# A change to a kernel

A Trainium2 kernel in Tile. Each change is traced through the code before it is run; then its result is given, and at the end why.

## The inputs

From the reference program:

~~~python
D_MODEL = 1024
BATCH = 1
SEQ = 512
DEPTH = 2
GRID_W = 64
CTX_LEN = 256
HEAD_DIM = 64
NA_HEADS = 8
NA_WIDTH = NA_HEADS * HEAD_DIM
WIN_R = 8
WIN_C = 16
GQA_Q_HEADS = 8
GQA_KV_HEADS = 2
GQA_GROUP = GQA_Q_HEADS // GQA_KV_HEADS
GQA_WIDTH = GQA_Q_HEADS * HEAD_DIM
GQA_KV_WIDTH = GQA_KV_HEADS * HEAD_DIM
Q_BLOCK = 128
ROPE_THETA = 10000.0
ROT_AXIS = HEAD_DIM // 2
EPS = 1e-6
SPLIT_SIZES = (NA_WIDTH, NA_WIDTH, GQA_KV_WIDTH, GQA_KV_WIDTH,
               NA_WIDTH, GQA_WIDTH, NA_WIDTH, GQA_WIDTH, D_MODEL, D_MODEL)
KV_COLS = 2 * NA_WIDTH + 2 * GQA_KV_WIDTH
IN_COLS = sum(SPLIT_SIZES)
kernel_name = "hybrid_na_gqa_prefix_dit"
_drawn_inputs = setup_inputs
def setup_inputs(seed: int = 0) -> dict:
    key = jax.random.key(seed)
    ks = jax.random.split(key, 16)
    f32 = jnp.float32
    nrm = lambda k, shape, s: jax.random.normal(k, shape, f32) * s
    return {
        "x": nrm(ks[0], (BATCH, SEQ, D_MODEL), 1.0),
        "c": nrm(ks[1], (BATCH, D_MODEL), 1.0),
        "ctx": nrm(ks[2], (BATCH, CTX_LEN, D_MODEL), 1.0),
        "c_ctx": nrm(ks[3], (D_MODEL,), 1.0),
        "w_ada": nrm(ks[4], (DEPTH, D_MODEL, 3 * D_MODEL), D_MODEL ** -0.5),
        "b_ada": nrm(ks[5], (DEPTH, 3 * D_MODEL), 0.02),
        "norm_g": 1.0 + nrm(ks[6], (DEPTH, D_MODEL), 0.05),
        "w_in": nrm(ks[7], (DEPTH, D_MODEL, IN_COLS), D_MODEL ** -0.5),
        "q_norm_a": 1.0 + nrm(ks[8], (DEPTH, HEAD_DIM), 0.05),
        "k_norm_a": 1.0 + nrm(ks[9], (DEPTH, HEAD_DIM), 0.05),
        "q_norm_b": 1.0 + nrm(ks[10], (DEPTH, HEAD_DIM), 0.05),
        "k_norm_b": 1.0 + nrm(ks[11], (DEPTH, HEAD_DIM), 0.05),
        "rpb": nrm(ks[12], (DEPTH, NA_HEADS, 2 * WIN_R - 1, 2 * WIN_C - 1), 0.1),
        "w_o_a": nrm(ks[13], (DEPTH, NA_WIDTH, D_MODEL), NA_WIDTH ** -0.5),
        "w_o_b": nrm(ks[14], (DEPTH, GQA_WIDTH, D_MODEL), GQA_WIDTH ** -0.5),
        "w_out": nrm(ks[15], (DEPTH, D_MODEL, D_MODEL), D_MODEL ** -0.5),
    }
def setup_inputs(seed=0):
    import zlib
    import numpy as np
    out = dict(_drawn_inputs(seed))
    spreads = {}
    factors = {'b_ada': 3.645,
     'norm_g': 3.98,
     'q_norm_a': 8.0,
     'k_norm_a': 8.0,
     'q_norm_b': 8.0,
     'k_norm_b': 8.0,
     'rpb': 8.0}
    for name, (base, spread) in spreads.items():
        noise = np.random.default_rng([zlib.crc32(name.encode()), seed]).standard_normal(out[name].shape)
        drawn = base * np.exp(spread * noise) if base else spread * noise
        out[name] = __import__('jax').numpy.asarray(drawn.astype(out[name].dtype))
    for name, factor in factors.items():
        out[name] = (out[name] * factor).astype(out[name].dtype)
    return out
~~~

## The kernel

This version passes the check below. Parts that the changes do not touch are left out, as marked.

~~~python
from contextlib import ExitStack
import concourse.bass as bass
import concourse.tile as tile
from concourse import mybir
from concourse._compat import with_exitstack
F32 = mybir.dt.float32
F32R = mybir.dt.float32r
AF = mybir.ActivationFunctionType
ALU = mybir.AluOpType
AX = mybir.AxisListType.X
DM = 1024
NLAT = 512
NCTX = 256
NTOK = NLAT + NCTX
HD = 64
GRID_W = 64
ROWS = 8
KT = DM // 128
EPS = 1e-6
NEG = -1.0e30
NP_NA = 7
# ... lines 22 to 27 stand in the diff
    return ap.bitcast(F32R)
def F(ap):
    return ap.bitcast(F32)
@with_exitstack
def hybrid_kernel(es: ExitStack, tc, x, ctx, cvec, w_ada, b_ada, small, gvec, w_in, w_o_a, w_o_b, w_out,
                  bias_int, bias_edge, rope, ident_d, out):
    nc = tc.nc
    V, S, G, T = nc.vector, nc.scalar, nc.gpsimd, nc.tensor
    cp = es.enter_context(tc.tile_pool(name="cp", bufs=1))
    bigp = es.enter_context(tc.tile_pool(name="bigp", bufs=9))
    wp = es.enter_context(tc.tile_pool(name="wp", bufs=8))
    sp = es.enter_context(tc.tile_pool(name="sp", bufs=3))
    drp = es.enter_context(tc.tile_pool(name="drp", bufs=1, space=bass.MemoryType.DRAM))
    uid = [0]
    def nm(s):
        uid[0] += 1
        return f"{s}_{uid[0]}"
    def big(name):
        return bigp.tile([128, 3072], F32, tag="big", name=nm(name))
# ... lines 47 to 49 left out
        if "es" in pm:
            pm["es"].close()
        pm["es"] = ExitStack()
        for kind, (bufs, cols) in kinds.items():
            pool = tc.tile_pool(name=nm("ps" + kind), bufs=bufs, space=bass.MemoryType.PSUM, reuse_waits="tile")
            pm[kind] = (pm["es"].enter_context(pool), cols)
    def psw(n=512, kind="w"):
        pool, cols = pm[kind]
        return pool.tile([128, cols], F32, tag=kind, name=nm("ps" + kind))[:, :n]
    x0, ctx0 = x[0], ctx[0]
    x_lat = x0.rearrange("(r c) d -> c r d", c=GRID_W)
# ... lines 61 to 66 stand in the diff
        return ctx0[(t - 4) * 128:(t - 3) * 128, :]
    es_n = ExitStack()
    open_ps(w=(6, 512), t=(2, 512))
    ident = cp.tile([128, 128], F32, name="ident")
    nc.sync.dma_start(ident, ident_d)
    st_es = ExitStack()
    stp = st_es.enter_context(tc.tile_pool(name="stp", bufs=1))
    crow = stp.tile([16, 128], F32, name="crow")
    nc.sync.dma_start(crow, cvec)
    stg = stp.tile([52, 128], F32, name="stg")
    nc.sync.dma_start(stg, small)
    hx0 = [[big("hx") for _ in range(2)] for _ in range(2)]
    yT = [big("yT") for _ in range(2)]
    xts0 = []
    npool = es_n.enter_context(tc.tile_pool(name="nrm", bufs=2, reuse_waits="tile"))
    def load_x(t):
        xt = npool.tile([128, DM], F32, tag="x", name=nm("x"), bufs=6)
        nc.sync.dma_start(xt, x_src(t))
        xts0.append(xt)
    for t in range(4):
        load_x(t)
    ehalf = cp.tile([128, 8], F32, name="ehalf")
    G.memset(ehalf, -0.5)
    ones = cp.tile([128, 128], F32, name="ones")
    G.memset(ones, 1.0)
    cth = stp.tile([16, 128], F32, name="cth")
    S.activation(cth, crow, AF.Tanh, scale=0.5)
    csl = stp.tile([16, 128], F32, name="csl")
    V.scalar_tensor_tensor(csl, cth, 1.0, crow, ALU.add, ALU.mult)
    V.tensor_scalar(csl, csl, 0.5, None, ALU.mult)
    scol = cp.tile([128, 8, 2], F32, name="scol")
# ... lines 98 to 100 left out
    sc4 = cp.tile([128, 8, 4], F32R, name="sc4")
    V.tensor_copy(sc4[:, :, 0:2], scol)
    V.tensor_tensor(sc4[:, :, 2:4], scol, F(sc4[:, :, 0:2]), ALU.subtract)
    gcol = cp.tile([128, 52], F32, name="gcol")
# ... lines 105 to 107 left out
    modc = cp.tile([128, 2, 2, 16], F32, name="modc")
    def raw_tile():
        return wp.tile([128, 512], F32, tag="raw", name=nm("raw"), bufs=3)
    def mod_finish(l, sums, k0, k1):
        for v in range(2):
            sh, sc = modc[:, l, v, k0:k1], modc[:, l, v, 8 + k0:8 + k1]
            V.tensor_tensor(sh, sums[:, 0, :, v], gcol[:, 16 * l + k0:16 * l + k1], ALU.add)
            V.tensor_tensor(sc, sums[:, 1, :, v], gcol[:, 16 * l + 8 + k0:16 * l + 8 + k1], ALU.add)
            V.tensor_scalar(sc, sc, 1.0, 32.0, ALU.add, ALU.mult)
            V.tensor_tensor(sc, sc, gcol[:, 32 + 8 * l + k0:32 + 8 * l + k1], ALU.mult)
    def ada_part(q, pool):
        src = w_ada[0].rearrange("r (a n) -> r a n", a=3)
        pt = psw(512, "t")
        for k in range(KT):
            w = pool.tile([128, 512], F32, tag="rawx", name=nm("rawx"), bufs=7)
            nc.sync.dma_start(w.rearrange("p (a n) -> p a n", a=2),
                              src[128 * k:128 * k + 128, 0:2, 256 * q:256 * q + 256])
            hi = wp.tile([128, 512], F32R, tag="whi", name=nm("whi"))
            S.copy(hi, w)
            lo = wp.tile([128, 512], F32R, tag="wlo", name=nm("wlo"))
            (G if k % 2 == 1 else V).tensor_tensor(lo, w, F(hi), ALU.subtract)
            T.matmul(pt[0:4], sc4[:, k, :], hi, start=k == 0, stop=False)
            T.matmul(pt[0:4], sc4[:, k, :], lo, start=False, stop=k == KT - 1)
        row = pool.tile([4, 512], F32, tag="row", name=nm("row"), bufs=1)
        S.copy(row, pt[0:4])
# ... lines 133 to 135 left out
        sums = pool.tile([128, 2, 2, 2], F32, tag="sums", name=nm("sums"))
        pv = pt.rearrange("p (a f v) -> p a f v", a=2, f=2)
        V.tensor_copy(sums, pv[:, :, :, 0:2])
        V.tensor_tensor(sums, sums, pv[:, :, :, 2:4], ALU.add)
        mod_finish(0, sums, 2 * q, 2 * q + 2)
    def ada_steps(l, col0, nv, pool, done):
        st = {}
        def step(k):
            if k == 0:
                st["a"] = [pool.tile([128, 512], F32, tag=f"acc{v}", name=nm("acc"), bufs=1) for v in range(nv)]
            w = pool.tile([128, 512], F32, tag="rawb", name=nm("rawb"), bufs=2)
            nc.sync.dma_start(w, w_ada[l, 128 * k:128 * k + 128, col0:col0 + 512])
            for v, a in enumerate(st["a"]):
                if k == 0:
                    V.tensor_scalar(a, w, scol[:, k, v:v + 1], None, ALU.mult)
                else:
                    V.scalar_tensor_tensor(a, w, scol[:, k, v:v + 1], a, ALU.mult, ALU.add)
# ... lines 153 to 162 stand in the diff
                    for f in range(4):
                        T.matmul(pt[:, 2 * f + v:2 * f + v + 1], accs[v][:, 128 * f:128 * f + 128],
                                 ones[:, 0:1], start=True, stop=True)
                f0 = 4 * (ch % 2)
                V.tensor_copy(sums[:, ch // 2, f0:f0 + 4, :], pt.rearrange("p (f v) -> p f v", v=2))
                if ch == 3:
                    mod_finish(l, sums, 0, 8)
            res += ada_steps(l, 512 * ch, 2, pool, done)
        return res
    def ada_gate(l, pool, nv):
# ... lines 173 to 175 left out
        res = []
        for ch in range(2):
            def done(accs, ch=ch):
                for v in range(nv):
                    pt = psw(512, "t")
                    T.matmul(pt, ones, accs[v], start=True, stop=True)
                    g = gv[:, v, 512 * ch:512 * ch + 512]
                    V.tensor_tensor(g, pt, brow[:, 512 * ch:512 * ch + 512], ALU.add)
                    V.tensor_scalar(g, g, 0.5, None, ALU.mult)
            res += ada_steps(l, 2048 + 512 * ch, nv, pool, done)
        return gv, res
    def rstd(ss, n, eps_n, w):
        a = sp.tile([128, 8], F32, tag="rsa", name=nm("rsa"))
        G.tensor_scalar(a[:, :w], ss, eps_n, None, ALU.add)
        b = sp.tile([128, 8], F32, tag="rsb", name=nm("rsb"))
        G.tensor_tensor(b[:, :w], a[:, :w], ehalf[:, :w], ALU.pow)
        return b[:, :w]
    def make_hx(l, t, xt, hx, pool):
        full = pool.tile([128, 8, 128], F32, tag="full", name=nm("full"), bufs=2)
        ss = sp.tile([128, 1], F32, tag="ss1", name=nm("ss1"))
        S.activation(full.rearrange("p a b -> p (a b)"), xt, AF.Square, accum_out=ss)
        rs = rstd(ss, 1, DM * EPS, 1)
        y = pool.tile([128, DM], F32, tag="y", name=nm("y"), bufs=1)
        V.tensor_scalar(y, xt, rs, None, ALU.mult)
        v = 0 if t < 4 else 1
        full = pool.tile([128, 8, 128], F32, tag="full", name=nm("full"), bufs=2)
        for h in range(2):
# ... lines 203 to 205 left out
            for k in range(4):
                kk = 4 * h + k
                S.activation(full[:, kk, :], pt[:, 128 * k:128 * k + 128], AF.Identity,
                             bias=modc[:, l, v, kk:kk + 1], scale=modc[:, l, v, 8 + kk:9 + kk])
            hi = hx[0][h].rearrange("p (k n) -> p k n", k=4)[:, :, 128 * t:128 * t + 128]
            lo = hx[1][h].rearrange("p (k n) -> p k n", k=4)[:, :, 128 * t:128 * t + 128]
            V.tensor_copy(R(hi), full[:, 4 * h:4 * h + 4, :])
            V.tensor_tensor(R(lo), full[:, 4 * h:4 * h + 4, :], hi, ALU.subtract)
    def start_y(t, pool, yT):
# ... lines 215 to 217 left out
        S.activation(junk, xt, AF.Square, accum_out=ss)
        rs = rstd(ss, 1, DM * EPS, 1)
        V.tensor_scalar(xt, xt, rs, None, ALU.mult)
        for h in range(2):
            pt = psw(512, "t")
            for k in range(4):
                T.transpose(pt[:, 128 * k:128 * k + 128], xt[:, 512 * h + 128 * k:512 * h + 128 * k + 128], ident)
            d = yT[h].rearrange("p (k n) -> p k n", k=4)[:, :, 128 * t:128 * t + 128]
            (S.copy if h else V.tensor_copy)(d, pt.rearrange("p (k n) -> p k n", k=4))
    def start_mod(k, yT, hx):
        d = yT[k // 4].rearrange("p (k n) -> p k n", k=4)[:, k % 4, :]
        for v, (n0, n1) in enumerate(((0, 512), (512, 768))):
            V.tensor_scalar(d[:, n0:n1], d[:, n0:n1], modc[:, 0, v, 8 + k:9 + k], modc[:, 0, v, k:k + 1],
                            ALU.mult, ALU.add)
# ... lines 232 to 250 stand in the diff
    def mm3(ps, lhs, rhs, first, last):
        T.matmul(ps, lhs[0], rhs[0], start=first, stop=False)
        T.matmul(ps, lhs[0], rhs[1], start=False, stop=False)
        T.matmul(ps, lhs[1], rhs[0], start=False, stop=last)
    def tok_mm(ps, w, n, a, t, k0, k1):
        for k in range(k0, k1):
            hi, lo = a(0, k), a(1, k)
            mm3(ps, (R(hi[:, 128 * t:128 * t + 128]), R(lo[:, 128 * t:128 * t + 128])),
                (w[k][0][:, :n], w[k][1][:, :n]), k == 0, k == KT - 1)
    def tok_proj(w, n, a, t, evac):
        ps = psw(n)
        tok_mm(ps, w, n, a, t, 0, KT)
        evac(t, ps)
    def chan_proj(w, f, a, n0, n1, evac):
        ps = psw(n1 - n0)
        nk = len(w)
        for k in range(nk):
            hi, lo = a(0, k), a(1, k)
            mm3(ps, (w[k][0][:, 128 * f:128 * f + 128], w[k][1][:, 128 * f:128 * f + 128]),
                (R(hi[:, n0:n1]), R(lo[:, n0:n1])), k == 0, k == nk - 1)
        evac(f, n0, n1, ps)
    hp = {}
    def run(fill, n):
        for _ in range(min(n, len(fill))):
            fill.pop(0)()
    def head_rstd(ps, nh):
        sq = hp["p"].tile([128, 512], F32, tag="sq", name=nm("sq"), bufs=2)
        S.activation(sq[:, :64 * nh], ps, AF.Square)
        ss = sp.tile([128, 8], F32, tag="ss8", name=nm("ss8"))
        V.tensor_reduce(ss[:, :nh], sq[:, :64 * nh].rearrange("p (h d) -> p h d", d=64), AX, ALU.add)
        return rstd(ss[:, :nh], nh, HD * EPS, nh)
    def mul_heads(dst, ps, rs, nh):
        V.tensor_tensor(dst.rearrange("p (h d) -> p h d", d=64),
                        ps.rearrange("p (h d) -> p h d", d=64),
                        rs.unsqueeze(2).to_broadcast([128, nh, 64]), ALU.mult)
    def to_channels(y, npair, dst, t, perm, g):
# ... lines 287 to 290 left out
        if perm and t in (0, 3):
            src = pt.rearrange("p (j s n) -> p j s n", j=npair, s=2)
            d = dst[:, :, 0:512].rearrange("p j (s n) -> p j s n", n=64)
            if t == 0:
                d = d[:, :, 0:3:2, :]
            else:
                src, d = src[:, :, ::-1, :], d[:, :, 1:8:6, :]
        else:
            c0 = 128 * t + (64 if perm and t < 4 else 0)
            src = pt.rearrange("p (j n) -> p j n", j=npair)
            d = dst[:, :, c0:c0 + 128]
        if g is None:
            S.copy(d, src)
        else:
            S.activation(d, src, AF.Copy, scale=g)
    def evac_na(dst, perm, g):
        def f(t, ps):
            rs = head_rstd(ps, 8)
            y = hp["p"].tile([128, 512], F32, tag="y", name=nm("y"), bufs=2)
            mul_heads(y, ps, rs, 8)
            to_channels(y, 4, dst, t, perm, g)
        return f
    def split_v(ps, hi, lo, hi_src=None):
        S.copy(R(hi), ps)
        V.tensor_tensor(R(lo), ps, hi, ALU.subtract)
    def evac_va(dsts):
        def f(t, ps):
            d = dsts[t // 3].rearrange("p (t n) -> p t n", t=3)[:, t % 3, :]
            d = d.rearrange("p (r q d) -> p r q d", q=4, d=64)
            s = ps.rearrange("p (r e d) -> p r e d", e=2, d=64)
            hi, lo = d[:, :, 0:4:3, :], d[:, :, 1:3, :]
            split_v(s, hi, lo)
# ... lines 323 to 331 stand in the diff
        if tb is not None:
# ... lines 333 to 339 stand in the diff
        ntok = NTOK if first else NLAT
        qt = 6 if first else 4
        a_hx = lambda part, k: hx_k(hx, part, k)
        spans = [(0, 512), (512, 768)] if first else [(0, 512)]
        W = w_in[l]
# ... lines 345 to 350 stand in the diff
            w, pss = [], [psw() for t in range(6)]
            for q in range(4):
                mid(q)
                w += load_w(W, C_AK, 512, 2, mix_lo, 2 * q)
                for t in range(6):
                    tok_mm(pss[t], w, 512, a_hx, t, 2 * q, 2 * q + 2)
            hp["p"] = bgp_es.enter_context(tc.tile_pool(name=f"cp{l}", bufs=1, reuse_waits="tile"))
# ... lines 358 to 364 stand in the diff
            for t in range(6):
                tok_proj(w, 512, a_hx, t, evac_na(kav, False, gk))
            bg = []
        per_bg = -(-len(bg) // (6 + qt))
        va = [big("va0"), big("va1")]
        w = load_w(W, C_AV, 512, KT, mix_lo)
        for t in range(6):
# ... lines 372 to 415 stand in the diff
                    if eng is None:
                        V.tensor_scalar(p[:, c0:c1], p[:, c0:c1], r[:, i:i + 1], 0.5, ALU.mult, ALU.mult)
                    else:
                        G.tensor_scalar(r[:, i:i + 1], r[:, i:i + 1], 0.5, None, ALU.mult)
                        G.tensor_tensor(p[:, c0:c1], p[:, c0:c1],
                                        r[:, i:i + 1].to_broadcast([128, c1 - c0]), ALU.mult)
            def transpose_split(blocks, n0=0, n1=512):
                pt = psw(512, "t")
                for src, c0 in blocks:
                    if c0 is None:
                        T.transpose(pt.rearrange("p (s n) -> p s n", n=64)[:, 0:8:7, :], src, ident)
                    else:
                        T.transpose(pt[:, c0:c0 + 128], src, ident)
                hi = att["p"].tile([128, 512], F32R, tag="pth", name=nm("pth"))
                lo = att["p"].tile([128, 512], F32R, tag="ptl", name=nm("ptl"))
                S.copy(hi[:, n0:n1], pt[:, n0:n1])
                V.tensor_tensor(lo[:, n0:n1], pt[:, n0:n1], F(hi[:, n0:n1]), ALU.subtract)
                return hi, lo
            def head_out(po, e, dst):
                n = dst.shape[-1]
                m, o = 64 * e, 64 * (1 - e)
                t1 = att["p"].tile([128, 512], F32, tag="ho", name=nm("ho"), bufs=1)
                S.copy(t1[m:m + 64, :n], po[o:o + 64, :n])
                V.tensor_tensor(t1[m:m + 64, :n], po[m:m + 64, :n], t1[m:m + 64, :n], ALU.add)
                G.tensor_tensor(dst, dst, t1[m:m + 64, :n], ALU.mult)
            def rows(a, half):
                return a[64 * half:64 * half + 64]
            def k_tile(e, zero):
                kh = att["p"].tile([128, 768], F32R, tag=f"kh{e}", name=nm("kh"), bufs=1)
                kl = att["p"].tile([128, 768], F32R, tag=f"kl{e}", name=nm("kl"), bufs=1)
                if zero:
                    V.tensor_scalar(rows(kl, 1 - e).rearrange("p (a b) -> p a b", b=128),
                                    rows(ones, 1 - e).unsqueeze(1).to_broadcast([64, 6, 128]),
                                    0.0, None, ALU.mult)
                return kh, kl
            def stage_k(src, e, kh, kl, dup):
                k = rows(src, e)
                V.tensor_copy(rows(kh, e), k)
                S.copy(rows(kh, 1 - e), k)
                G.tensor_tensor(rows(kl, e), k, F(rows(kh, e)), ALU.subtract)
                if dup:
                    S.copy(rows(kl, 1 - e), F(rows(kl, e)))
            def stage_q(src, e):
                n = 768 if first else 512
                qs = att["p"].tile([128, n], F32R, tag=f"qs{e}", name=nm("qs"), bufs=1)
                q = rows(src, e)[:, :n]
                S.copy(rows(qs, e), q)
                V.tensor_tensor(rows(qs, 1 - e), q, F(rows(qs, e)), ALU.subtract)
# ... lines 464 to 470 left out
            def ctx_scores(q, kh, kl):
# ... lines 472 to 479 left out
                for i in range(2):
                    S.activation(p[:, 256 * i:256 * i + 256], pss[:, 256 * i:256 * i + 256], AF.Exp,
# ... lines 482 to 484 left out
            def ctx_values(p, vsl, dst, e):
                hi, lo = transpose_split(
# ... lines 487 to 489 left out
                for k in range(2):
                    T.matmul(po, vsl(4 + k), hi[:, 256 * k:256 * k + 256], start=k == 0, stop=False)
                    T.matmul(po, vsl(4 + k), lo[:, 256 * k:256 * k + 256], start=False, stop=k == 1)
                head_out(po, e, dst)
            def p_tile():
                return att["p"].tile([128, att["w"]], F32, tag="p", name=nm("p"), bufs=att["np"])
            def ps_score(n=512):
                return psw(n, "s")
            def open_att(name, width, n_p):
                st = ExitStack()
                att["p"] = st.enter_context(tc.tile_pool(name=name, bufs=2, reuse_waits="tile"))
                att["w"], att["np"] = width, n_p
# ... lines 502 to 509 stand in the diff
            V.memset(bedg[:, 256:512], 0.0)
            V.memset(bedg[0:64, 128:256], NEG)
            V.memset(bedg[64:128, 0:128], NEG)
            def load_bias(h):
                nc.sync.dma_start(bint[:, 0:256], bias_int[l, h])
                for i in range(2):
                    nc.sync.dma_start(bedg[64 * i:64 * i + 64, 128 * i:128 * i + 128],
                                        bias_edge[l, h, 64 * i:64 * i + 64])
            def na_scores(h, q, kh, kl):
                load_bias(h)
                ps_ = []
                for i in range(4):
# ... lines 522 to 536 left out
                    V.tensor_tensor_reduce(p[:, :512], pss, bedg if i == 0 else bint, -1.0, 3e38,
                                           ALU.add, ALU.min, mx[:, 0:1])
                    r = sp.tile([128, 2], F32, tag="r", name=nm("r"), bufs=8)
                    S.activation(p[:, :512], p[:, :512], AF.Exp, bias=mx[:, 0:1], scale=-1.0,
                                 accum_out=r[:, 0:1])
                    softmax_tail(p, 512, r[:, 0:1], [(0, 512)], G if i in NA_POOL else None)
                    ps_.append(p)
                return ps_
            def na_values(h, ps_):
                pe, p0, p1, p2 = ps_
                e = h % 2
                def vsl(t):
                    d = va[t // 3].rearrange("p (t n) -> p t n", t=3)[:, t % 3, :]
                    return R(d[:, 128 * h:128 * h + 128])
                po = psw(512, "v")
                for k in range(2):
                    c0 = 256 + 128 * k
                    hi, lo = transpose_split(
                        [(pe[:, c0:c0 + 128], None)]
                        + [(pp[:, c0:c0 + 128], 64 + 128 * i) for i, pp in enumerate((p0, p1, p2))])
                    T.matmul(po, vsl(4 + k), hi, start=k == 0, stop=False)
                    T.matmul(po, vsl(4 + k), lo, start=False, stop=False)
                hi, lo = transpose_split([(pe[:, 0:128], None), (p0[:, 0:128], 64), (p0[:, 128:256], 192),
                                          (p1[:, 0:128], 320)], 0, 448)
                for a in (hi, lo):
                    T.matmul(po[:, 0:192], vsl(0), a[:, 0:192], start=False, stop=False)
                    T.matmul(po[:, 64:320], vsl(1), a[:, 192:448], start=False, stop=False)
                hi, lo = transpose_split([(pe[:, 128:256], None), (p1[:, 128:256], 64), (p2[:, 0:128], 192),
                                          (p2[:, 128:256], 320)], 64, 512)
                for a in (hi, lo):
                    T.matmul(po[:, 192:448], vsl(2), a[:, 64:320], start=False, stop=False)
                    T.matmul(po[:, 320:512], vsl(3), a[:, 320:512], start=False, stop=a is lo)
# ... lines 569 to 585 stand in the diff
                kh, kl = akt[e]
                stage_k(kav[:, j, :], e, kh, kl, False)
                q = stage_q(qav[:, j, :], e)
                ps_ = na_scores(h, q, kh, kl)
                return ps_, ctx_scores(q, kh, kl) if first else None
            def values_of(dst, f):
                def g(h, st):
                    vsl = f(h, st[0])
                    if first:
                        e = h % 2
# ... lines 596 to 603 stand in the diff
            hp["p"] = bp_es.enter_context(tc.tile_pool(name=f"bp{l}", bufs=2, reuse_waits="tile"))
            tabs = hp["p"].tile([128, 2, 2, 4, 64], F32, name=nm("tabs"), bufs=1)
            cosn = hp["p"].tile([128, 2, 4, 64], F32, name=nm("cosn"), bufs=1)
            nc.sync.dma_start(cosn, rope)
            gbc = hp["p"].tile([128, 2, 64], F32, name=nm("gbc"), bufs=1)
            nc.sync.dma_start(gbc, gvec[:, 128 * l:128 * l + 128].to_broadcast([128, 128]))
# ... lines 610 to 616 stand in the diff
            def evac_bkv(t, ps):
                rs = head_rstd(ps[:, 0:128], 2)
                if t < 4:
                    rope_heads(1, ps[:, 0:128], rs, tabs[:, 1, 0, t], tabs[:, 1, 1, t], kbv, t)
                else:
                    rope_heads(1, ps[:, 0:128], rs, gbc[:, 1, :], None, kbv, t)
                s = ps[:, 128:256].rearrange("p (h d) -> p h d", d=64)
                d = vb[:, t].rearrange("p h (q d) -> p h q d", d=64)
                S.copy(R(d[:, :, 0, :]), s)
                S.copy(R(d[:, :, 2, :]), s)
                V.tensor_tensor(R(d[:, :, 1, :]), s, d[:, :, 0, :], ALU.subtract)
            w = load_w(W, C_BKV, 256, KT, mix_lo)
# ... lines 629 to 635 stand in the diff
                    rope_heads(4, ps, rs, tabs[:, 0, 0, t], tabs[:, 0, 1, t], qbv, t)
                else:
                    rope_heads(4, ps, rs, gbc[:, 0, :], None, qbv, t)
            for t in range(qt):
                tok_proj(w, 512, a_hx, t, evac_bq)
            zb = big("zb")
# ... lines 642 to 651 stand in the diff
            def gq_scores(q, kh, kl):
                ps_ = []
                for i in range(4):
                    pss = ps_score(768)
                    scores(pss, q[:, 128 * i:128 * i + 128], kh, kl,
                           [(0, 512, cut(0, 512)), (512, 256, cut(512, 768))])
                    p = p_tile()
                    mx = sp.tile([128, 2], F32, tag="mx", name=nm("mx"), bufs=8)
                    V.tensor_reduce(mx[:, 0:1], pss, AX, ALU.max, negate=True)
                    r = sp.tile([128, 2], F32, tag="r", name=nm("r"), bufs=8)
                    S.activation(p, pss, AF.Exp, bias=mx[:, 0:1], accum_out=r[:, 0:1])
                    softmax_tail(p, 768, r[:, 0:1], [(0, 768)], G if i in GQ_POOL else None)
                    ps_.append(p)
                return ps_
            def gq_values(h, ps_):
                e, kv = h % 2, h // 4
                def vsl(t):
                    return R(vb[:, t, kv, 64 * e:64 * e + 128])
                po = psw(512, "v")
                for k in range(6):
                    hi, lo = transpose_split([(pp[:, 128 * k:128 * k + 128], 128 * i)
                                              for i, pp in enumerate(ps_)])
                    T.matmul(po, vsl(k), hi, start=k == 0, stop=False)
                    T.matmul(po, vsl(k), lo, start=False, stop=k == 5)
                zv = zb.rearrange("p (f n) -> p f n", f=4)
                head_out(po, e, zv[64 * e:64 * e + 64, h // 2, 0:512])
                return vsl
            def gq_first(h):
                kh, kl = gkt[h // 4]
# ... lines 681 to 733 stand in the diff
            for t in range(nt):
                xt = xv[t // 3][:, t % 3, :]
                nc.sync.dma_start(xt, x_src(t) if first else xs1[128 * t:128 * t + 128, :])
                xts.append(xt)
            a_m = lambda part, k: mg[k // 4][part][:, k % 4, :]
            for n in range(2):
                w = load_w(w_out[l], 512 * n, 512, KT, mix_lo)
                def evac_o(t, ps, n=n):
                    cs = slice(512 * n, 512 * n + 512)
                    t1 = mp.tile([128, 512], F32, tag="t1", name=nm("t1"), bufs=2)
                    V.tensor_tensor(t1, ps, gv[:, 0 if t < 4 else 1, cs], ALU.mult)
                    xt = xts[t]
                    V.tensor_tensor(xt[:, cs], xt[:, cs], t1, ALU.add)
                    if not first:
                        nc.sync.dma_start(o_lat[16 * t:16 * t + 16][:, :, cs], xt[:, cs])
                    elif n == 1:
                        if t < 4:
                            nc.sync.dma_start(xs1[128 * t:128 * t + 128, :], xt)
                        late.append(lambda: make_hx(1, t, xt, nxt(), mp))
                late = []
                for t in range(nt):
                    tok_proj(w, 512, a_m, t, evac_o)
                    run(late, len(late) - 1)
                run(late, len(late))
# ... lines 758 to 772 left out
    def nxt():
        if not hx1:
            hx1.extend([[big("hx") for _ in range(2)] for _ in range(2)])
# ... lines 776 to 778 left out
_INS = ['x', 'ctx', 'cvec', 'w_ada', 'b_ada', 'small', 'gvec', 'w_in', 'w_o_a', 'w_o_b', 'w_out',
        'bias_int', 'bias_edge', 'rope', 'ident']
_OUTS = [((1, 512, 1024), 'float32')]
def _layout(inputs):
# ... lines 783 to 798 left out
    half = 16
    inv = (1.0 / (np.float32(10000.0) ** (np.arange(half, dtype=np.float32) / np.float32(half)))).astype(np.float32)
# ... lines 801 to 812 left out
def kernel(**inputs):
# ... lines 814 to 821 left out
    for name in _INS:
        a = _np.ascontiguousarray(inputs[name])
        arrays[f"in_{name}_dram"] = a
        args.append(nc.dram_tensor(f"in_{name}_dram", a.shape, _mybir.dt.from_np(a.dtype), kind="ExternalInput").ap())
    for i, (shape, dtype) in enumerate(_OUTS):
        dt = _mybir.dt.from_np(_np.dtype(dtype))
        args.append(nc.dram_tensor(f"out_{i}_dram", shape, dt, kind="ExternalOutput").ap())
# ... lines 829 to 833 left out
~~~

## The check

Each version is built for the chip and then run in the instruction-level simulator with its race detector on. The run must end, and the outputs must be finite and agree with the reference within bounds. A version can fail by a data race, a semaphore race, a deadlock, NaN or inf, wrong values, a read of memory that it has not written, or a refusal by the build. The simulator fills memory that was never written with NaN and refuses most reads of bytes that still belong to an earlier tile. Tile gives a tile its slot at its first write; tiles of one tag take their slots in the order in which the code first writes them, while other ready work may be reordered; a deadlock over slots is found when the kernel is built.

## Change 1, to the kernel above

~~~diff
--- before.py
+++ after.py
@@ -22,6 +22,8 @@
 NP_GQ = 7
 NA_POOL = (1, 3)
 GQ_POOL = (1, 3)
+GATES = (2, 2)
+BG_C, BG_A = range(0, 2), range(2, 4)
 C_AK, C_AV, C_BKV, C_AQ, C_BQ, C_AZ, C_BZ, C_GA, C_GB = (
     0, 512, 1024, 1280, 1792, 2304, 2816, 3328, 4352)
 def R(ap):
@@ -61,6 +63,7 @@
     o_lat = out[0].rearrange("(r c) d -> c r d", c=GRID_W)
     xs1 = drp.tile([NLAT, DM], F32, name="xs1")
     zs = drp.tile([128, 4, NTOK], F32, name="zs")
+    gs = [drp.tile([128, 4, NTOK], F32, name=f"gs{c}") for c in range(4)]
     def x_src(t):
         if t < 4:
             return x_lat[16 * t:16 * t + 16]
@@ -153,10 +156,11 @@
             if k == KT - 1:
                 done(st["a"])
         return [lambda k=k: step(k) for k in range(KT)]
-    def ada_cols(l, pool):
-        sums = cp.tile([128, 2, 8, 2], F32, name=nm("sums"), tag="sums")
+    sums1 = cp.tile([128, 2, 8, 2], F32, name="sums1")
+    def ada_cols(l, pool, chunks):
+        sums = sums1
         res = []
-        for ch in range(4):
+        for ch in chunks:
             def done(accs, ch=ch):
                 pt = psw(8, "t")
                 for v in range(2):
@@ -232,19 +236,33 @@
         hi, lo = hx_k(hx, 0, k), hx_k(hx, 1, k)
         S.copy(R(hi), d)
         (G if k % 3 == 2 else V).tensor_tensor(R(lo), d, hi, ALU.subtract)
-    def load_w(src, col0, n, nk, lo_eng, k0=0):
+    def load_w(src, col0, n, nk, lo_eng, k0=0, own=None):
+        pool, x = (wp, "") if own is None else (own, "x")
         res = []
         for k in range(k0, k0 + nk):
             raw = raw_tile()
             nc.sync.dma_start(raw[:, :n], src[128 * k:128 * k + 128, col0:col0 + n])
-            hi = wp.tile([128, 512], F32R, tag="whi", name=nm("whi"))
+            hi = pool.tile([128, 512], F32R, tag="whi" + x, name=nm("whi"), bufs=8)
             S.copy(hi[:, :n], raw[:, :n])
-            lo = wp.tile([128, 512], F32R, tag="wlo", name=nm("wlo"))
+            lo = pool.tile([128, 512], F32R, tag="wlo" + x, name=nm("wlo"), bufs=8)
             e = lo_eng(k)
             e.tensor_tensor(lo[:, :n], raw[:, :n], F(hi[:, :n]), ALU.subtract)
             res.append((hi, lo))
         return res
+    def load_w2(src, col0, nk, lo_eng):
+        res = []
+        for i in range(nk // 2):
+            raw = raw_tile()
+            nc.sync.dma_start(raw.rearrange("p (k n) -> p k n", k=2),
+                              src[256 * i:256 * i + 256, col0:col0 + 256].rearrange("(k p) n -> p k n", k=2))
+            hi = wp.tile([128, 512], F32R, tag="whi", name=nm("whi"), bufs=8)
+            S.copy(hi, raw)
+            lo = wp.tile([128, 512], F32R, tag="wlo", name=nm("wlo"), bufs=8)
+            lo_eng(i).tensor_tensor(lo, raw, F(hi), ALU.subtract)
+            res += [(hi[:, c:c + 256], lo[:, c:c + 256]) for c in (0, 256)]
+        return res
     pool_lo = lambda k: G
+    bq_lo = lambda k: G if k % 4 == 0 else V
     mix_lo = lambda k: V if k % 2 == 1 else G
     def hx_k(hx, part, k):
         return hx[part][k // 4].rearrange("p (k n) -> p k n", k=4)[:, k % 4, :]
@@ -323,9 +341,9 @@
         return f
     def rope_heads(npair, ps, rs, ta, tb, dst, t):
         nh, n = 2 * npair, 128 * npair
-        y = hp["p"].tile([128, 512], F32, tag="ry", name=nm("ry"), bufs=3)
+        y = hp["p"].tile([128, 512], F32, tag="ry", name=nm("ry"), bufs=2)
         mul_heads(y[:, :n], ps, rs, nh)
-        r = hp["p"].tile([128, 512], F32, tag="rr", name=nm("rr"), bufs=3)
+        r = hp["p"].tile([128, 512], F32, tag="rr", name=nm("rr"), bufs=2)
         yv = y[:, :n].rearrange("p (h d) -> p h d", d=64)
         rv = r[:, :n].rearrange("p (h d) -> p h d", d=64)
         V.tensor_tensor(rv, yv, ta.unsqueeze(1).to_broadcast([128, nh, 64]), ALU.mult)
@@ -333,7 +351,7 @@
             G.tensor_tensor(yv, yv, tb.unsqueeze(1).to_broadcast([128, nh, 64]), ALU.mult)
             rg = r[:, :n].rearrange("p (g s j) -> p g s j", s=2, j=16)
             yg = y[:, :n].rearrange("p (g s j) -> p g s j", s=2, j=16)
-            G.tensor_tensor(rg, rg, yg[:, :, ::-1, :], ALU.add)
+            V.tensor_tensor(rg, rg, yg[:, :, ::-1, :], ALU.add)
         to_channels(r, npair, dst, t, False, None)
     def layer(l, hx, nxt, mid):
         first = l == 0
@@ -345,6 +363,75 @@
         gq = gcol[:, 48 + 2 * l:49 + 2 * l]
         gk = cp.tile([128, 1], F32, name=nm("gk"))
         V.tensor_scalar(gk, gcol[:, 49 + 2 * l:50 + 2 * l], 8.0, None, ALU.mult)
+        att = {}
+        def fill_chunks(col0, dst, spill, silu, eng):
+            def evac(f, n0, n1, ps):
+                if spill is None:
+                    d = dst().rearrange("p (f n) -> p f n", f=4)[:, f, n0:n1]
+                else:
+                    d = att["p"].tile([128, 512], F32, tag="zt", name=nm("zt"), bufs=2)[:, :n1 - n0]
+                S.activation(d, ps, AF.Tanh, scale=0.5)
+                if silu:
+                    V.scalar_tensor_tensor(d, d, 1.0, ps, ALU.add, ALU.mult)
+                if spill is not None:
+                    nc.sync.dma_start(spill[:, f, n0:n1], d)
+            res = []
+            for i in range(2):
+                st = {}
+                def ld(i=i, st=st):
+                    st["w"] = load_w2(W, col0 + 256 * i, KT, eng)
+                res.append((ld, [lambda f=f, n0=n0, n1=n1, i=i, st=st:
+                                 chan_proj(st["w"], f, a_hx, n0, n1, lambda f, a, b, ps: evac(2 * i + f, a, b, ps))
+                                 for f in range(2) for n0, n1 in spans]))
+            return res
+        def in_order(chunks):
+            res = [ld for ld, _ in chunks[:2]]
+            for i, (_, pieces) in enumerate(chunks):
+                res += pieces
+                if i + 2 < len(chunks):
+                    res.append(chunks[i + 2][0])
+            return res
+        tg = [None] * 4
+        n_na = GATES[l]
+        c_keep = (n_na + 1) // 2
+        def g_chunks(c, keep, eng=mix_lo):
+            col0 = (C_GA, C_GB, C_GA + 512, C_GB + 512)[c]
+            return fill_chunks(col0, lambda: tg[c], None if keep else gs[c], False, eng)
+        gated = {}
+        def hilo_tiles(name):
+            return [big(name + part).rearrange("p (f n) -> p f n", f=4) for part in "hl"]
+        def hilo(src, dst, fs):
+            sv = src.rearrange("p (f n) -> p f n", f=4)
+            for f in fs:
+                S.copy(R(dst[0][:, f, :ntok]), sv[:, f, :ntok])
+                G.tensor_tensor(R(dst[1][:, f, :ntok]), sv[:, f, :ntok], dst[0][:, f, :ntok], ALU.subtract)
+        def load_tg(c):
+            nc.sync.dma_start(tg[c].rearrange("p (f n) -> p f n", f=4)[:, :, :ntok], gs[c][:, :, :ntok])
+        def o_chunks(br, prepare, evac):
+            src = (w_o_a if br == "a" else w_o_b)[l]
+            act = lambda part, k: gated[br][part][:, k, :]
+            res = []
+            for i in range(4):
+                st = {}
+                def ld(i=i, st=st):
+                    st["w"] = load_w2(src, 256 * i, 4, mix_lo)
+                pieces = [lambda f=f, n0=n0, n1=n1, i=i, st=st:
+                          chan_proj(st["w"], f, act, n0, n1, lambda f, a, b, ps: evac(2 * i + f, a, b, ps))
+                          for f in range(2) for n0, n1 in spans]
+                res.append((ld, ([prepare] if i == 0 and prepare else []) + pieces))
+            return res
+        def prepare():
+            gated["a"] = hilo_tiles("ga")
+            hilo(za, gated["a"], range(4))
+            for c in (0, 2):
+                if tg[c] is None:
+                    tg[c] = big("tg")
+                    load_tg(c)
+        def tg_part(c, f, n0, n1):
+            return tg[2 * (f // 4) + c].rearrange("p (f n) -> p f n", f=4)[:, f % 4, n0:n1]
+        def evac_a(f, n0, n1, ps):
+            a = tg_part(0, f, n0, n1)
+            V.scalar_tensor_tensor(a, a, 1.0, ps, ALU.add, ALU.mult)
         bgp_es = ExitStack()
         kav = big("ka").rearrange("p (j n) -> p j n", j=4)
         if first:
@@ -358,7 +445,7 @@
             ev = evac_na(kav, False, gk)
             for t in range(6):
                 ev(t, pss[t])
-            bg = ada_cols(1, hp["p"])
+            bg = ada_cols(1, hp["p"], BG_C)
         else:
             hp["p"] = bgp_es.enter_context(tc.tile_pool(name=f"cp{l}", bufs=1, reuse_waits="tile"))
             w = load_w(W, C_AK, 512, KT, mix_lo)
@@ -372,44 +459,20 @@
             tok_proj(w, 512, a_hx, t, evac_va(va))
             run(bg, per_bg)
         qav = big("qa").rearrange("p (j n) -> p j n", j=4)
-        w = load_w(W, C_AQ, 512, KT, mix_lo)
+        w = load_w(W, C_AQ, 512, KT, mix_lo, own=hp["p"])
+        za = big("za")
+        fill = fill_chunks(C_AZ, lambda: za, None, True, mix_lo) + fill_chunks(C_BZ, None, zs, True, mix_lo)
+        gates = []
+        for c in range(4):
+            gates += g_chunks(c, c == c_keep)
+        fill = in_order(fill + gates[:n_na])
+        run(fill, 2)
         for t in range(qt):
             tok_proj(w, 512, a_hx, t, evac_na(qav, True, gq))
             run(bg, per_bg)
         run(bg, len(bg))
         bgp_es.close()
-        att = {}
         if True:
-            def z_pieces(col0, dst, eng=pool_lo, spill=None):
-                st = {}
-                def evac(f, n0, n1, ps):
-                    if spill is None:
-                        d = dst.rearrange("p (f n) -> p f n", f=4)[:, f, n0:n1]
-                    else:
-                        d = att["p"].tile([128, 512], F32, tag="zt", name=nm("zt"), bufs=2)[:, :n1 - n0]
-                    S.activation(d, ps, AF.Tanh, scale=0.5)
-                    V.scalar_tensor_tensor(d, d, 1.0, ps, ALU.add, ALU.mult)
-                    if spill is not None:
-                        nc.sync.dma_start(spill[:, f, n0:n1], d)
-                def ld():
-                    st["w"] = load_w(W, col0, 512, KT, eng)
-                res = [ld]
-                for f in range(4):
-                    for n0, n1 in spans:
-                        res.append(lambda f=f, n0=n0, n1=n1: chan_proj(st["w"], f, a_hx, n0, n1, evac))
-                return res
-            def g_pieces(col0, dst, eng=pool_lo):
-                st = {}
-                def evac(f, n0, n1, ps):
-                    d = dst.rearrange("p (f n) -> p f n", f=4)[:, f, n0:n1]
-                    S.activation(d, ps, AF.Tanh, scale=0.5)
-                def ld():
-                    st["w"] = load_w(W, col0, 512, KT, eng)
-                res = [ld]
-                for f in range(4):
-                    for n0, n1 in spans:
-                        res.append(lambda f=f, n0=n0, n1=n1: chan_proj(st["w"], f, a_hx, n0, n1, evac))
-                return res
             def softmax_tail(p, n, r, pieces, eng=None):
                 V.reciprocal(r, r)
                 for i, (c0, c1) in enumerate(pieces):
@@ -502,8 +565,6 @@
                 return st
             open_ps(w=(2, 512), t=(2, 512), s=(3, 512), v=(1, 512))
             na_es = open_att(f"na{l}", 512, NP_NA)
-            za = big("za")
-            fill = z_pieces(C_AZ, za) + z_pieces(C_BZ, None, pool_lo, zs)
             bint = att["p"].tile([128, 512], F32, tag="bint", name=nm("bint"), bufs=1)
             bedg = att["p"].tile([128, 512], F32, tag="bedg", name=nm("bedg"), bufs=1)
             V.memset(bint[:, 256:512], 0.0)
@@ -569,17 +630,23 @@
                 zv = za.rearrange("p (f n) -> p f n", f=4)
                 head_out(po, e, zv[64 * e:64 * e + 64, h // 2, 0:512])
                 return vsl
-            def pipeline(fill, spread, scores_of, values_of):
+            def pipeline(fill, spread, scores_of, values_of, last=None, bg=()):
                 n = len(fill)
+                per_bg = -(-len(bg) // 8)
                 prev = None
                 for h in range(8):
                     st = scores_of(h)
                     if prev is not None:
                         values_of(h - 1, prev)
                     run(fill, len(fill) - (n - n * min(h + 1, spread) // spread))
+                    run(bg, per_bg)
                     prev = st
+                if last is not None:
+                    run(fill, len(fill))
+                    last()
                 values_of(7, prev)
                 run(fill, len(fill))
+            run(fill, len(spans))
             akt = [k_tile(e, True) for e in range(2)]
             def na_first(h):
                 j, e = h // 2, h % 2
@@ -596,8 +663,8 @@
                         zv = dst.rearrange("p (f n) -> p f n", f=4)
                         ctx_values(st[1], vsl, zv[64 * e:64 * e + 64, h // 2, 512:768], e)
                 return g
-            run(fill, 1 + len(spans))
-            pipeline(fill, 9, na_first, values_of(za, na_values))
+            bg = ada_cols(1, att["p"], BG_A) if first else []
+            pipeline(fill, 9, na_first, values_of(za, na_values), bg=bg)
             na_es.close()
             open_ps(w=(5, 512), t=(3, 512))
             bp_es = ExitStack()
@@ -610,7 +677,7 @@
             V.tensor_scalar(gbc[:, 1, :], gbc[:, 1, :], 8.0, None, ALU.mult)
             for i in range(2):
                 for j in range(2):
-                    G.tensor_tensor(tabs[:, i, j], cosn[:, j],
+                    V.tensor_tensor(tabs[:, i, j], cosn[:, j],
                                     gbc[:, i, :].unsqueeze(1).to_broadcast([128, 4, 64]), ALU.mult)
             vb = big("vb")[:, 0:2304].rearrange("p (t h n) -> p t h n", t=6, h=2)
             kbv = big("kb")[:, 0:768].rearrange("p (j n) -> p j n", j=1)
@@ -629,7 +696,9 @@
             for t in range(6):
                 tok_proj(w, 256, a_hx, t, evac_bkv)
             qbv = big("qb").rearrange("p (j n) -> p j n", j=4)
-            w = load_w(W, C_BQ, 512, KT, mix_lo)
+            w = load_w(W, C_BQ, 512, KT, bq_lo, own=hp["p"])
+            fill = in_order(gates[n_na:] + o_chunks("a", prepare, evac_a))
+            run(fill, 2)
             def evac_bq(t, ps):
                 rs = head_rstd(ps, 8)
                 if t < 4:
@@ -642,10 +711,8 @@
             bp_es.close()
             gq_es = open_att(f"gq{l}", 768, NP_GQ)
             open_ps(w=(1, 512), t=(2, 512), s=(2, 1024), v=(1, 512))
-            tga = [big("tga0"), None]
-            tgb = [None, None]
-            nc.sync.dma_start(zb.rearrange("p (f n) -> p f n", f=4)[:, :, :ntok], zs[:, :, :ntok])
-            fill = g_pieces(C_GA, tga[0], mix_lo)
+            tg[c_keep] = big("tg")
+            run(fill, len(spans))
             gkt = [k_tile(e, False) for e in range(2)]
             for e in range(2):
                 stage_k(kbv[:, 0, :], e, gkt[e][0], gkt[e][1], True)
@@ -681,53 +748,40 @@
                 q = stage_q(qbv[:, h // 2, :], h % 2)
                 ps_ = gq_scores(q, kh, kl)
                 return ps_, ctx_scores(q, kh, kl) if first else None
-            run(fill, 1 + len(spans))
-            pipeline(fill, 9, gq_first, values_of(zb, gq_values))
+            def early():
+                for c in (1, 3):
+                    if tg[c] is None:
+                        tg[c] = big("tg")
+                        load_tg(c)
+                gated["b"] = hilo_tiles("gb")
+                hilo(zb, gated["b"], range(3))
+            pipeline(fill, 8, gq_first, values_of(zb, gq_values), early)
             gq_es.close()
         with tc.tile_pool(name=f"mrg{l}", bufs=1, reuse_waits="tile") as mp:
             open_ps(w=(6, 512), t=(2, 512))
             extra = lambda name: mp.tile([128, 3072], F32, tag="extra", name=nm(name))
             gv, bg = ada_gate(l, mp, 2 if first else 1)
-            tgb[0], tga[1], tgb[1] = big("tgb0"), big("tga1"), extra("tgb1")
-            fill = g_pieces(C_GB, tgb[0]) + g_pieces(C_GA + 512, tga[1]) + g_pieces(C_GB + 512, tgb[1])
-            per_bg = -(-len(bg) // len(fill))
-            while fill:
-                run(fill, 1)
-                run(bg, per_bg)
+            per_bg = 1 if first else 2
+            hilo(zb, gated["b"], [3])
+            mg = []
+            def evac_b(f, n0, n1, ps):
+                a, b = tg_part(0, f, n0, n1), tg_part(1, f, n0, n1)
+                V.scalar_tensor_tensor(b, b, 1.0, ps, ALU.add, ALU.mult)
+                V.tensor_tensor(a, a, b, ALU.add)
+                hi, lo = [m[:, f % 4, n0:n1] for m in mg[f // 4]]
+                S.copy(R(hi), a)
+                V.tensor_tensor(R(lo), a, hi, ALU.subtract)
+            chunks = o_chunks("b", None, evac_b)
+            chunks[0][0]()
+            for i in range(4):
+                if i < 3:
+                    chunks[i + 1][0]()
+                if i % 2 == 0:
+                    mg.append(hilo_tiles("m"))
+                for piece in chunks[i][1]:
+                    piece()
+                    run(bg, per_bg)
             run(bg, len(bg))
-            def hilo(src, name):
-                hi, lo = big(name + "h"), big(name + "l")
-                sv = src.rearrange("p (f n) -> p f n", f=4)
-                hv = hi.rearrange("p (f n) -> p f n", f=4)
-                lv = lo.rearrange("p (f n) -> p f n", f=4)
-                for f in range(4):
-                    S.copy(R(hv[:, f, :ntok]), sv[:, f, :ntok])
-                    G.tensor_tensor(R(lv[:, f, :ntok]), sv[:, f, :ntok], hv[:, f, :ntok], ALU.subtract)
-                return hv, lv
-            gate_a = hilo(za, "ga")
-            gate_b = hilo(zb, "gb")
-            ach = {"a": lambda part, k: gate_a[part][:, k, :], "b": lambda part, k: gate_b[part][:, k, :]}
-            mg = []
-            for half in range(2):
-                ta = tga[half].rearrange("p (f n) -> p f n", f=4)
-                tb = tgb[half].rearrange("p (f n) -> p f n", f=4)
-                mh, ml = big("mh"), big("ml")
-                mhv = mh.rearrange("p (f n) -> p f n", f=4)
-                mlv = ml.rearrange("p (f n) -> p f n", f=4)
-                mg.append((mhv, mlv))
-                def evac_a(f, n0, n1, ps, ta=ta):
-                    V.scalar_tensor_tensor(ta[:, f, n0:n1], ta[:, f, n0:n1], 1.0, ps, ALU.add, ALU.mult)
-                def evac_b(f, n0, n1, ps, ta=ta, tb=tb, mhv=mhv, mlv=mlv):
-                    a, b = ta[:, f, n0:n1], tb[:, f, n0:n1]
-                    V.scalar_tensor_tensor(b, b, 1.0, ps, ALU.add, ALU.mult)
-                    V.tensor_tensor(a, a, b, ALU.add)
-                    S.copy(R(mhv[:, f, n0:n1]), a)
-                    V.tensor_tensor(R(mlv[:, f, n0:n1]), a, mhv[:, f, n0:n1], ALU.subtract)
-                for br, wd, ev in (("a", w_o_a, evac_a), ("b", w_o_b, evac_b)):
-                    w = load_w(wd[l], 512 * half, 512, 4, mix_lo)
-                    for f in range(4):
-                        for n0, n1 in spans:
-                            chan_proj(w, f, ach[br], n0, n1, ev)
             nt = 6 if first else 4
             xv = [a.rearrange("p (t n) -> p t n", t=3) for a in (big("xt0"), extra("xt1"))]
             xts = []
~~~

### Trace

1. The diff in order.
 - Constants `GATES`, `BG_C`, `BG_A`; four DRAM tiles `gs0..gs3`.
 - `sums1` moves out of `ada_cols`, which takes `chunks`.
 - `load_w` gains `own` (tags whix/wlox, bufs 8); new `load_w2` puts two 256-wide k-slices in one 512 tile.
 - `rope_heads`: ry/rr bufs 3 to 2, one add moves G to V.
 - `fill_chunks`, `in_order`, `g_chunks`, `hilo`, `o_chunks`, `prepare`, `evac_a` move to the layer's start.
 - The AQ weights go to the phase pool; za and fill start before the q projection.
 - `pipeline` gains `last` and `bg`; gate projections and w_o_a run inside attention; the merge does w_o_b only.

2. Does each index in `BG_C`, `BG_A` fill sums? `done` writes `sums[:, ch // 2, f0:f0+4]`; ch 0..1 run in layer 0's K/V/Q phase and 2..3 in the NA phase. `mod_finish` runs at ch == 3, after all four. `sums1` is one bufs=1 tile used only by `ada_cols(1, ...)`, called twice in the first layer. It is allocated once and both calls name it, so 0..1 persist. modc[:,1] is read in `make_hx(1, ...)`, in the merge, later. Ordered.

3. `ada_cols(1, att["p"], BG_A)` opens acc0, acc1 (bufs=1) and rawb (2) in the NA pool: 16 steps, `per_bg` = 2, eight heads run exactly 16. The `bg` list is emptied before `na_es.close()`. In the earlier phase bg has 16 steps, `per_bg` = ceil(16/12) = 2, ending before `bgp_es.close()`. The matmul `pt = psw(8,"t")` exists in both PSUM layouts.

4. `load_w2` shapes: src rows 256i..256i+256, 256 columns, `"(k p) n -> p k n"` with k=2 gives p=128. This blocking is on the DRAM side; the SBUF side is p, k, n with p leading. Slices c = 0, 256 are k = 2i and 2i+1. `chan_proj` with f in 0..1 reads columns 128f..128f+128 of a 256 slice: in bounds. nk = len(w) = 8 for W, 4 for w_o. `ld` for w_in: col0 + 256i, i in 0..1, and evac index 2i+f gives 0..3. For w_o, i in 0..3 gives 0..7; `tg_part` uses f//4 and f%4. `g_chunks` c = 0..3 are GA, GB, GA+512, GB+512, so `2*(f//4)+c` with c=0 for a and 1 for b matches.

5. Closure check: `evac` parameters f,n0,n1 are supplied by lambda with `evac(2 * i + f, ...)`. In the pieces the inner lambda's `i` binds the outer lambda's default. The inner lambda shadows `f`, and `chan_proj` passes its own f. Correct. In `g_chunks`, `tg[c]` has c as an argument: fixed.

6. Weight slots: whi has 8 slots. One `load_w2` with nk=8 takes 4, with nk=4 takes 2. `in_order` loads two chunks ahead (8 slots), then pieces 0, then load of chunk 2, and so on. With run(fill,2) before the q projection, the AQ weights sit in whix, so they hold none of these 8. The AV weights' 8 slots are released by their matmuls, issued before. `att["p"]` does not exist during run(fill,2), which only loads. Fill has 2+2+2 = 6 chunks in NA.

7. First NA pieces: `run(fill, len(spans))`, 2 or 1 pieces, precede akt. These are za pieces with f=0, spill None, so no `att["p"]` use. za pieces f=0 finish; head 0's `head_out` needs za f=0 (h//2=0) in `values_of(0)`, at h=1.

8. Are za pieces ahead of each use? Layer 0 fill: 2 loads + 6 chunks of 4 pieces + 4 loads = 30; less 2 and 2 leaves 26. With spread 9, run after h: targets done = 26(h+1)//9 roughly: `n - n*...//spread` is nested as `len(fill) - (n - n*min/spread)`, running until n - n*(h+1)//9 remain. After h=0: 2; h=1: 5; h=2: 8; h=3: 11. Order of the remainder: za i=0 pieces f1 (2), load, za i=1 pieces f2 (2), f3 (2), load, ... Value h needs f=h//2. values(2) runs in trip 3, with 8 done: f1 (done at 2). values(4) runs in trip 5 with 17 done: f2 needs 5. values(6) in trip 7: f3 needs 7. Closed. Layer 1: spans 1; 2 per chunk: 6·2+4 = 16, less 1 = 15. values(2) at trip 3: done 15·3//9 = 5; f1 is the first. Closed.

9. Spills: zt needs `att["p"]` of the NA pool. After `na_es.close()`, in the GQ phase the fill's gate pieces: `gates[n_na:]` is the two chunks of the kept c. `gates` is ordered c=0 (2), c=1 (2), ... each `g_chunks` returns 2 entries! `gates += ` over four c gives 8 entries, and `gates[:n_na]` with n_na=2 takes only c=0's two halves. c_keep = (2+1)//2 = 1. So NA spills gs[0]; GQ does c=1 (kept) and c=2, 3 (spilled). That agrees: n_na counts half-chunks, c_keep is the first c of the GQ phase. Step 6's six chunks stand: za 2, zs 2, gate 2.

10. In the GQ phase `tg[1] = big("tg")` precedes `run(fill, len(spans))`. Fill = in_order(6 gate + 4 o = 10 chunks); run(fill,2) loads two. `prepare` runs at o chunk 0: za hilo, then `tg[0]`, `tg[2]` loaded from gs. gs[0] was written in NA; gs[2] by fill entries 2..3, earlier. DRAM tiles are tracked by Tile, so the loads wait. `early` runs after the fill is emptied and loads tg[3]; tg[1] is not None. gs[3] written by then.

11. zb is now read where? Formerly `nc.sync.dma_start(zb..., zs)`. The hunk removes this line together with tga/tgb. Does another line load it? The hunk at `zb = big("zb")` prints context `zb = big("zb")`, followed by lines left out between the hunks; the region "lines 642 to 651 stand in the diff" shows `bp_es.close()`, `gq_es`, `open_ps`, the four removed/added lines, gkt, stage_k. Numbering settles it: old line 641 is `zb = big("zb")` and the hunk starts at 642 with `bp_es.close()` and ends at 651 with the `stage_k` call; printed line 652 is `def gq_scores`. No hidden line lies between. After the change `zs` is named only at its allocation and in `fill_chunks(C_BZ, None, zs, True, mix_lo)`, which writes it through `nc.sync.dma_start(spill[:, f, n0:n1], d)`. No printed line reads `zs`.

12. Who then writes zb before its first read? `early` and the merge call `hilo(zb, ...)`, which read it. `gq_values` does `head_out(po, e, zv[...])`, whose last line is `G.tensor_tensor(dst, dst, t1[m:m + 64, :n], ALU.mult)`: it reads dst as an input. For h=0 that is partitions 0..63, f=0, columns 0..511. No earlier writer under the name zb exists in either layer, and no other tile aliases it. Layer 0's context columns 512:768 reach zb only through `values_of(zb, ...)` and `ctx_values`, which ends in the same `head_out`. The read happens on every schedule.

13. Which failure shows? Slots of "big" at this point: hx 4, za, vb, kb, qb = 8, and tg[1] first written by `run(fill, len(spans))` makes 9. kb is released after `stage_k`, so zb, whose first write is the multiply in head 0, can take a slot that served earlier tiles. The bytes are stale data of another tile, never written as zb, and the simulator refuses such a read. Finite or NaN output would come only if that refusal did not act.

14. Does a slot deadlock come first, at build? At `prepare` every gate piece precedes it, so hx's 4 slots free up: gah, gal, tg0, tg2 take them beside vb, qb, za, zb, tg1, totalling 9. In `early`, za's slot serves tg3 and ga's two serve gb, since `run(fill, len(fill))` has ended all w_o_a pieces. In the merge vb and qb free two for the first m pair; the second pair follows the release of zb, tg0 and tg1. No cycle is found.

15. Remaining places. `evac_a` writes tg[0]/tg[2] after `load_tg`. `hilo(zb, ..., range(3))` at `last` covers heads 0..5, whose values have run; [3] follows values(7). `V` on tabs and the rope add uses SBUF operands, all starting at partition 0. PSUM access stays on V and S. The space total of the phase pools cannot be formed from the printed lines.

16. Weighing: the index, slot and order checks close, but the load of zb from zs is gone, and head 0 of the global attention in layer 0 must multiply into bytes that zb never wrote. That is certain on every schedule. The forecast is a refused read of unwritten or stale memory; NaN or wrong values are the lesser alternatives.

Verdict before the run: it reads memory that it has not written, or goes out of bounds (chance of passing: 3 in 100).

### Result

The version read memory that it had not written, or went out of bounds.

~~~text
RuntimeError: Attempt to read data for sbuf tensor zb_995_4264 (id: 804) accessed memory that's potentially conflicting with
  - kb_825_3586 (line 48, id: 658)
~~~

## Trying a fix

Steps 11 to 13 found this fault: `zb_995_4264` (id 804) is read by the multiply in `head_out` with no load from `zs`. `kb_825_3586` (line 48, id 658) is the earlier holder of the bytes. Placing the load after `stage_k` lets `kb` be released first.

~~~diff
--- before.py
+++ after.py
@@ -717,4 +717,5 @@
             for e in range(2):
                 stage_k(kbv[:, 0, :], e, gkt[e][0], gkt[e][1], True)
+            nc.sync.dma_start(zb.rearrange("p (f n) -> p f n", f=4)[:, :, :ntok], zs[:, :, :ntok])
             def gq_scores(q, kh, kl):
                 ps_ = []
~~~

The load writes every column of `zb` that `head_out` and `hilo` read, after all `zs` pieces. Four `hx` tiles, `za`, `vb`, `kb`, `qb` and `tg[1]` fill the nine slots; `zb` takes the one that `kb` gives up after `stage_k`, so no slot waits on later code. No space is added. The remaining risk is a fault further on, in the moved gate and output projections, which the refused read hid. Chance of passing: 87 in 100.

The patched version passed the check.

The run confirms the cure: `zb` again holds the gate from `zs` before `head_out` multiplies into it, and no second fault showed in the simulator; the patched version was not run on a chip. Of the change only the deletion of this load is undone. The load now waits for `kb`'s readers in `stage_k`. Directly before `pipeline(fill, 8, gq_first, values_of(zb, gq_values), early)` would also be a place for it.

## Why change 1 failed

The deciding rule comes from the check as described and from the message: the simulator refuses most reads of bytes that still belong to an earlier tile. The message does not name the reading instruction; the multiply is the likely one, since `hilo(zb, ...)` comes later in the code. In the starting kernel the load that the change deleted protected it.

A chip would be harmed too (not run): by the code, the multiply would take leftover bytes in place of the gate, and the outputs would be wrong.

The trace in hindsight. The forecast was right, by the real cause. Steps 11 and 12 decided it, and step 13 went further and placed `zb` in a slot that had served an earlier tile, which the message bears out.

Step 8 has a false number: "values(4) runs in trip 5 with 17 done". The fill run before that call ends at trip 4, so 26·5//9 = 14 entries are done; 17 is the count after trip 5. The need of 5 is still met.

Step 11 read the hunk numbering to show that no hidden line lies between, so it did not rest on a guess. Its opening was wrong, though harmless: no hunk prints `zb = big("zb")`, which stands in the printed kernel, and no line is left out after it. Step 9 also began with a false reading, that `gates[n_na:]` is the two chunks of the kept c, and corrected it within the step: it is six chunks, for c = 1, 2 and 3. Step 15 left the pool space total open; the patched version passed with the same pools, which settles that doubt.

To carry over. When a change deletes or moves lines, check each deleted transfer: for a tile that is updated in place, find the line that first writes it, and for a spill buffer, find the line that still reads it back.
